# A change to a kernel

A Trainium2 kernel in Tile. Each change is traced through the code before it is run; then its result is given, and at the end why.

## The inputs

From the reference program:

~~~python
D_MODEL = 2048
BATCH = 1
SEQ = 1024
DEPTH = 1
DEC_BATCH = 1
DEC_SEQ = 32
PAST_LEN = 2048
CHUNK = 64
D_MIX = D_MODEL
W_GROUP = D_MIX // 4
W_A = W_GROUP
P_A = 64
H_A = W_A // P_A
N_A = 128
G_A = 2
K_A = 4
CONV_DIM_A = W_A + 2 * G_A * N_A
W_B = W_GROUP
D_B = 64
H_B = W_B // D_B
Q_BLOCK = 128
W_C = W_GROUP
H_C = 4
DH_C = W_C // H_C
K_C = 4
W_D = D_MIX - W_A - W_B - W_C
K_D = 31
SPLIT_SIZES = (W_A, CONV_DIM_A, H_A, W_B, W_B, W_B, W_B, W_C, W_C, H_C, H_C, W_D, W_D, W_D)
IN_COLS = sum(SPLIT_SIZES)
ALPHA = (2 * DEPTH) ** 0.25
BETA = (8 * DEPTH) ** -0.25
EPS = 1e-5
kernel_name = "hybrid_streaming_encoder_step"
~~~

The reference program's inputs, by name, type and shape:

~~~text
x_prompt: float32 [1, 1024, 2048]
x_sample: float32 [1, 32, 2048]
cache_k: float32 [1, 1, 2048, 8, 64]
cache_v: float32 [1, 1, 2048, 8, 64]
state_conv_a: float32 [1, 1, 3, 1024]
state_ssm: float32 [1, 1, 8, 64, 128]
state_conv_c: float32 [1, 1, 3, 512]
state_mlstm_c: float32 [1, 1, 4, 128, 128]
state_mlstm_n: float32 [1, 1, 4, 128]
state_mlstm_m: float32 [1, 1, 4]
state_conv_d: float32 [1, 1, 30, 512]
c_prompt: float32 [1, 2048]
c_sample: float32 [1, 2048]
w_mod: float32 [1, 2048, 6144]
b_mod: float32 [1, 6144]
w_in: float32 [1, 2048, 6160]
conv_a_w: float32 [1, 4, 1024]
conv_a_b: float32 [1, 1024]
dt_bias: float32 [1, 8]
a_log: float32 [1, 8]
d_skip: float32 [1, 8]
norm_a_w: float32 [1, 512]
conv_c_w: float32 [1, 4, 512]
conv_c_b: float32 [1, 512]
wq_c: float32 [1, 4, 128, 128]
wk_c: float32 [1, 4, 128, 128]
wv_c: float32 [1, 4, 128, 128]
ig_bias: float32 [1, 4]
fg_bias: float32 [1, 4]
norm_c_w: float32 [1, 512]
skip_c: float32 [1, 512]
conv_d_w: float32 [1, 31, 512]
conv_d_b: float32 [1, 512]
ln_d_g: float32 [1, 512]
ln_d_b: float32 [1, 512]
w_out: float32 [1, 2048, 2048]
ln_g: float32 [1, 2048]
ln_b: float32 [1, 2048]
~~~

## The kernel

This version passes the check below. Parts that the changes do not touch are left out, as marked.

~~~python
import concourse.bass as bass
import concourse.tile as tile
from concourse import mybir
from concourse._compat import with_exitstack
from concourse.masks import make_identity
F32 = mybir.dt.float32
F32R = mybir.dt.float32r
AF = mybir.ActivationFunctionType
ALU = mybir.AluOpType
PSUM = bass.MemoryType.PSUM
DRAM = bass.MemoryType.DRAM
P = 128
D = 2048
KD = D // P
SMP = 32
PAST = 2048
EPS = 1e-5
ALPHA = 2.0 ** 0.25
QSCALE = 0.125
KSCALE = 128.0 ** -0.5
CLAMP = 80.0
_CST = {}
# ... lines 23 to 31 left out
NCST = _n
T_ZA, T_XA, T_BA, T_CA = 0, 4, 8, 10
T_Q, T_K, T_V, T_G = 12, 16, 20, 24
T_XC, T_ZC = 28, 32
T_AD, T_BD, T_GD = 36, 40, 44
ORDER = (
# ... lines 38 to 47 left out
SLOT = 608
@with_exitstack
def step_kernel(ctx, tc, xp, xs, cst, wmss, wmg, bgate, win, wsm, wout, lng, lnb, ck, cv,
# ... lines 51 to 54 left out
    cp = ctx.enter_context(tc.tile_pool(name="cp", bufs=1))
    up = ctx.enter_context(tc.tile_pool(name="up", bufs=KD))
    wp = ctx.enter_context(tc.tile_pool(name="wp", bufs=3))
    io = ctx.enter_context(tc.tile_pool(name="io", bufs=20))
    wk = ctx.enter_context(tc.tile_pool(name="wk", bufs=13))
    sp = ctx.enter_context(tc.tile_pool(name="sp", bufs=2))
    dp = ctx.enter_context(tc.tile_pool(name="dp", bufs=1, space=DRAM))
    ps_ip = ctx.enter_context(tc.tile_pool(name="ps_ip", bufs=3, space=PSUM))
    ps_z = ctx.enter_context(tc.tile_pool(name="ps_z", bufs=2, space=PSUM))
    ps_s = ctx.enter_context(tc.tile_pool(name="ps_s", bufs=2, space=PSUM))
    ps_a = ctx.enter_context(tc.tile_pool(name="ps_a", bufs=1, space=PSUM))
    uid = [0]
    def nm(s):
        uid[0] += 1
        return f"{s}_{uid[0]}"
    def IO(s="io"):
        return io.tile([P, SLOT], F32, tag="io", name=nm(s))
    def WK(s="wk", shape=None):
        return wk.tile(shape or [P, SLOT], F32, tag="wk", name=nm(s))
    def ZT(s="z"):
        return ps_z.tile([P, 512], F32, tag="z", name=nm(s))
    def ST(s="s"):
        return ps_s.tile([P, 512], F32, tag="s", name=nm(s))
    def AT(s="a"):
        return ps_a.tile([P, 512], F32, tag="a", name=nm(s))
    def SM(w, s="sm", bufs=2, tag=None):
        return sp.tile([P, w], F32, tag=tag or f"sm_{s}", name=nm(s), bufs=bufs)
    def g4(ap, n):
        return ap.rearrange("p (a b) -> p a b", a=n)
    V = nc.vector
    A = nc.scalar
    G = nc.gpsimd
    T = nc.tensor
    cs = cp.tile([P, NCST], F32, name="cs")
    nc.sync.dma_start(cs, cst)
    def C(name, i=0, n=1):
        o, w = _CST[name]
        return cs[:, o + i:o + i + n]
    ident = cp.tile([P, P], F32, name="ident")
    make_identity(nc, ident)
    ones = cp.tile([P, P], F32, name="ones")
    G.memset(ones, 1.0)
    tri = cp.tile([P, P], F32, name="tri")
    G.affine_select(out=tri, in_=ones, pattern=[[1, P]], compare_op=ALU.is_ge, fill=0.0,
                    base=0, channel_multiplier=-1)
    eps = cp.tile([P, 1], F32, name="eps")
    G.memset(eps, EPS)
    mhalf = cp.tile([P, 1], F32, name="mhalf")
    G.memset(mhalf, -0.5)
    sel1 = cp.tile([P, 64], F32, name="sel1")
    sel2 = cp.tile([P, 64], F32, name="sel2")
    tmpsel = cp.tile([P, 64], F32, name="tmpsel")
    for sel, (s0, s1) in ((sel1, (0, 16)), (sel2, (32, 48))):
        G.affine_select(out=sel, in_=ones[:, :64], pattern=[[-1, 64]], compare_op=ALU.is_equal,
                        fill=0.0, base=-s0, channel_multiplier=1)
        G.affine_select(out=tmpsel, in_=ones[:, :64], pattern=[[-1, 64]], compare_op=ALU.is_equal,
                        fill=0.0, base=-s1, channel_multiplier=1)
        G.tensor_tensor(sel, sel, tmpsel, op=ALU.add)
    sgn = cp.tile([P, 1], F32, name="sgn")
    G.memset(sgn, 1.0)
    G.memset(sgn[32:64, :], -1.0)
    sbias = cp.tile([P, 1], F32, name="sbias")
    G.tensor_tensor(sbias, C("rb"), sgn, op=ALU.mult)
    mulc = cp.tile([P, 1], F32, name="mulc")
    A.activation(mulc, C("ral"), AF.Exp)
    V.tensor_scalar(mulc, mulc, -1.0, None, op0=ALU.mult)
    cT = g4(C("cT", 0, 32), KD)
    cpad = cp.tile([P, 2 * KD + 30], F32, name="cpad")
    V.memset(cpad[:, 2 * KD:], 0.0)
    V.tensor_copy(cpad[:, 0:2 * KD], C("cT", 0, 32))
    mhi = cp.tile([6, 1], F32, name="mhi")
    mlo = cp.tile([6, 1], F32, name="mlo")
    G.affine_select(out=mhi, in_=ones[0:6, 0:1], pattern=[[0, 1]], compare_op=ALU.is_ge, fill=0.0,
                    base=2, channel_multiplier=-1)
    V.tensor_scalar(mlo, mhi, -1.0, 1.0, op0=ALU.mult, op1=ALU.add)
    sel64 = cp.tile([P, 64], F32, name="sel64")
    G.tensor_tensor(sel64, ident[:, 0:64], ident[:, 64:128], op=ALU.add)
    shiftH = cp.tile([P, KD, 2], F32R, name="shiftH")
    shiftL = cp.tile([P, KD, 2], F32R, name="shiftL")
    biasT = cp.tile([P, 49, 2], F32, name="biasT")
    scale1 = cp.tile([P, KD, 2], F32, name="scale1")
    ca_car = cp.tile([P, 8, 3], F32, name="ca_car")
    cc_car = cp.tile([P, 4, 3], F32, name="cc_car")
    cd_car = cp.tile([P, 4, 30], F32, name="cd_car")
    cas_o = cp.tile([P, 8, 3], F32, name="cas_o")
    ccs_o = cp.tile([P, 4, 3], F32, name="ccs_o")
    cds_o = cp.tile([P, 4, 30], F32, name="cds_o")
    hstate = [cp.tile([P, 256], F32, name=f"hst{g}") for g in range(2)]
    cnst = [cp.tile([P, 130], F32, name=f"cn{h}") for h in range(4)]
    mcar = cp.tile([64, 1], F32, name="mcar")
    ksc = dp.tile([4, P, 512], F32, name="ksc")
    vsc = dp.tile([4, P, 512], F32, name="vsc")
    ysc = [dp.tile([KD, P, 544], F32, name=f"ysc{h}") for h in range(2)]
    gsc = dp.tile([2, D], F32, name="gsc")
    usc = dp.tile([KD, P, 512], F32, name="usc")
    gpk = [dp.tile([4, P, 544], F32, name=f"gpk{h}") for h in range(2)]
    def behind(ins, other):
        if other is not None:
            tc.add_manual_dep(ins.ins, other.ins.name, mybir.DependencyInfo(
                mybir.DependencyClass.NoSync, mybir.DependencyReason.DATA), reason="order")
        return ins
    inorder = tc.keep_in_program_order
    begun = [None]
    def mod_sum(o, kq, ws):
        for i in (3, 0, 1, 2):
            c0 = 2 * (4 * kq + i)
            yield T.matmul(o[32 * i:32 * i + 32], cpad[:, c0:c0 + 32], ws[i][:, 0:512], start=(kq == 0),
                           stop=(kq == 3), skip_group_check=True)
    def mod_group(g, part):
        o = ZT("mod")
        for kq in range(4):
            ws = []
            for i in range(4):
                wr = IO("wmr")
                nc.gpsimd.dma_start(wr[:, 0:512], wmss[g, 4 * kq + i, part])
                ws.append(wr)
                if i < 3:
                    yield 1
            with tc.high_priority():
                after = None
                for mm in mod_sum(o, kq, ws):
                    after = behind(mm, after)
            yield 1
        mod_columns(g, part, o, lambda i: i)
    def mod_columns(g, part, o, pin):
        pc = ST("modc")
        mr = WK("mr")
        V.tensor_copy(mr[:, 0:512], o)
        for j in range(4):
            pin(T.transpose(pc[:, j * P:(j + 1) * P], mr[:, j * P:(j + 1) * P], ident))
        cols = SM(8, "mods")
        V.tensor_reduce(g4(cols, 4), pc.rearrange("p (j i t) -> p j t i", j=4, i=4)[:, :, 0:2, :],
                        axis=mybir.AxisListType.X, op=ALU.add)
        ks = slice(4 * g, 4 * g + 4)
        if part == 1:
            V.scalar_tensor_tensor(scale1[:, ks, :], g4(cols, 4), 1.0,
                                   C("bmod", 16 + 4 * g, 4).to_broadcast([P, 4, 2]), op0=ALU.add, op1=ALU.add)
        else:
            sh = SM(8, "shf")
            V.tensor_tensor(g4(sh, 4), g4(cols, 4), C("bmod", 4 * g, 4).to_broadcast([P, 4, 2]), op=ALU.add)
            V.tensor_copy(shiftH[:, ks, :], g4(sh, 4))
            V.tensor_tensor(shiftL[:, ks, :], g4(sh, 4), shiftH[:, ks, :].bitcast(F32), op=ALU.subtract)
            for k in range(4 * g, 4 * g + 4):
                shift_columns(0, k)
    def load_norm(src, rows, keep):
        tiles = []
        for q in range(4):
            if keep and q < 3:
                t = up.tile([P, 546], F32, tag=("uh", "ul")[(len(keep) + q) % 2], name=nm("x"))
            else:
                t = WK("x")
            d = nc.sync.dma_start(t[:rows, 0:512], src[:, q * 512:(q + 1) * 512])
            if keep:
                inorder(d)
            tiles.append(t)
        st = SM(24, "bst", 3)
        for q in range(4):
            V.bn_stats(st[:rows, q * 6:(q + 1) * 6], tiles[q][:rows, 0:512])
        mv = SM(2, "bmv", 10)
        V.bn_aggr(mv[:rows], st[:rows])
        rs = SM(1, "brs", 10)
        A.activation(rs[:rows], mv[:rows, 1:2], AF.Sqrt, bias=eps[:rows])
        V.reciprocal(rs[:rows], rs[:rows])
        if keep:
            nb = SM(1, "bnb", 3)
            V.scalar_tensor_tensor(nb[:rows], mv[:rows, 0:1], -1.0, rs[:rows], op0=ALU.mult, op1=ALU.mult)
            for q in range(4):
                x = tiles[q][:rows, 0:512]
                if q % 2:
                    V.tensor_scalar(x, x, rs[:rows], nb[:rows], op0=ALU.mult, op1=ALU.add)
                else:
                    A.activation(x, x, AF.Identity, bias=nb[:rows], scale=rs[:rows])
        return tiles, mv, rs
    U = {}
    def new_u(h, k):
        U[h, k] = (up.tile([P, 546], F32R, tag="uh", name=nm("uh")), up.tile([P, 546], F32R, tag="ul", name=nm("ul")))
        return U[h, k]
    def shift_columns(h, k):
        uh, ul = U[h, k]
        G.tensor_copy(uh[:, 0:2], shiftH[:, k, :].bitcast(F32))
        G.tensor_copy(ul[:, 0:2], shiftL[:, k, :].bitcast(F32))
    def turn_x(xts, k):
        q, o = divmod(k, 4)
        xT = up.tile([P, 546], F32, tag=("uh", "ul")[k % 2], name=nm("xT")) if k < KD - 1 else IO("xT")
        pt = ST("xt")
        for t in range(4):
            inorder(T.transpose(pt[:, t * P:(t + 1) * P], xts[t][0][q][:, o * P:(o + 1) * P], ident))
# ... lines 242 to 249 left out
    def build_u0(xT, k):
        uh, ul = new_u(0, k)
        x, h = xT[:, 0:512], uh[:, 2:514]
        A.activation(h, x, AF.Copy, scale=scale1[:, k, 0:1])
        x2, h2 = xT[:, 512:544], uh[:, 514:546]
        A.activation(x2, x2, AF.Copy, scale=scale1[:, k, 1:2])
        G.tensor_copy(h2, x2)
        return (V.scalar_tensor_tensor(ul[:, 2:514], x, scale1[:, k, 0:1], h.bitcast(F32), op0=ALU.mult, op1=ALU.subtract),
                G.tensor_tensor(ul[:, 514:546], x2, h2.bitcast(F32), op=ALU.subtract))
    def prepare_u1(sts, k):
# ... lines 260 to 264 left out
        yield 1
        pt = ST("xt")
        for t in range(4):
            T.transpose(pt[:, t * P:(t + 1) * P], x4[:, t, :], ident)
# ... lines 269 to 271 left out
    def build_u1(k):
        with tc.high_priority():
            uf = WK("uf")
            nc.sync.dma_start(uf[:, 0:512], usc[k])
            uh, ul = new_u(1, k)
            A.copy(uh[:, 2:514], uf[:, 0:512])
            V.tensor_tensor(ul[:, 2:514], uf[:, 0:512], uh[:, 2:514].bitcast(F32), op=ALU.subtract)
            shift_columns(1, k)
    def split_w(src, shape, pool=None):
        wr = wp.tile(shape, F32, tag="wr", name=nm("wr"), bufs=2)
        nc.sync.dma_start(wr, src)
        p, th, tl = (pool, "io", "io") if pool else (wp, "wh", "wl")
        wh = p.tile(shape, F32R, tag=th, name=nm("wh"))
        wl = p.tile(shape, F32R, tag=tl, name=nm("wl"))
        A.copy(wh, wr)
        V.tensor_tensor(wl, wr, wh.bitcast(F32), op=ALU.subtract)
        return wh, wl, wr
    def spans(h, shift):
        if h == 0:
            return ((0, 0, 2, 274), (274, 272, 0, 272)) if shift else ((2, 0, 0, 272), (274, 272, 0, 272))
        return ((0, 0, 2, 258), (258, 256, 0, 256)) if shift else ((2, 0, 0, 512),)
    def col_tile(h, tid, shift=None):
        if shift is None:
            shift = h == 0
        src = win[tid]
        with tc.high_priority():
            w = [split_w(src[:, q * 1024:(q + 1) * 1024].rearrange("p (a b) -> p a b", a=8), [P, 8, P])
                 for q in range(2)]
        res = []
        sp_ = spans(h, shift)
        for i, (c0, t0, o, n) in enumerate(sp_):
            pt = ps_ip.tile([P, 512], F32, tag="ip", name=nm("ip"))
# ... lines 304 to 316 left out
    def evac(res, fn, tid, gap=0, base=0):
        with tc.high_priority():
            for pt, t0, n in res:
                m = min(n, 512 - t0)
                fn(base + t0, pt[:, 0:m], biasT[:, tid, 0:1])
                if n > m:
                    fn(base + 512 + gap, pt[:, m:n], biasT[:, tid, 1:2])
    def act_to(dst, func):
        def fn(o, p, b):
            A.activation(dst[:, o:o + p.shape[1]], p, func, bias=b)
        return fn
    def dve_to(dst):
        def fn(o, p, b):
            V.tensor_scalar(dst[:, o:o + p.shape[1]], p, b, None, op0=ALU.add)
        return fn
    R = {}
    def narrow(h):
        w = 544 if h == 0 else 512
        wb, hi = [], []
        with tc.high_priority():
            for q in range(2):
                wr = wp.tile([P, 8, P], F32, tag="wr", name=nm("wr"), bufs=2)
                nc.sync.dma_start(wr, wsm[:, q * 1024:(q + 1) * 1024].rearrange("p (a b) -> p a b", a=8))
                b_ = wp.tile([P, 8, P], F32R, tag="wh", name=nm("wb"))
                h_ = wp.tile([P, 8, P], F32R, tag="wl", name=nm("whi"))
# ... lines 342 to 351 left out
        for c0, t0, o, n in spans(h, h == 0):
            pt = ps_ip.tile([P, 512], F32, tag="ip", name=nm("ipn"))
# ... lines 354 to 363 left out
        for c0, n in ((0, 512),) if h else ((0, 272), (272, 272)):
            p1 = ST("sel1")
            T.matmul(p1[0:64, 0:n], sel1, raw[:, c0:c0 + n], start=True, stop=True)
            A.activation(v[0:64, c0:c0 + n], p1[0:64, 0:n], AF.Identity, bias=sbias[0:64], scale=sgn[0:64])
            p2 = ST("sel2")
            T.matmul(p2[0:64, 0:n], sel2, raw[:, c0:c0 + n], start=True, stop=True)
            A.activation(irow[0:64, c0:c0 + n], p2[0:64, 0:n], AF.Identity, bias=C("rig")[0:64])
# ... lines 371 to 399 left out
        bm = sp.tile([64, 5, 130], F32, tag="bm", name=nm("bm"), bufs=1)
# ... lines 401 to 416 left out
        acd = dp.tile([8, 544], F32, name=f"acd{h}")
        bmd = dp.tile([4, nch, 130], F32, name=f"bmd{h}")
# ... lines 419 to 421 left out
        col = sp.tile([P, 5, 32], F32, tag="col", name=nm("col"), bufs=2)
        for c in range(nch):
            c0 = c * P
            n = P if c < 4 else SMP
            pc = ST("rt")
            T.transpose(pc[0:n, 0:64], acu[0:64, c0:c0 + n], ident[0:64, 0:64])
            T.transpose(pc[0:n, 64:128], v[0:64, c0:c0 + n], ident[0:64, 0:64])
# ... lines 429 to 434 left out
    mprev0 = cp.tile([64, 1], F32, name="mprev0")
    def conv_in(h, tap, car, st, j):
        t = IO("cin")
        if h == 0:
            V.memset(t[:, 0:tap - 1], 0.0)
            V.tensor_copy(t[:, tap - 1 + 512:2 * (tap - 1) + 512], st)
        else:
            V.tensor_copy(t[:, 0:tap - 1], car[:, j, :])
        return t
    def conv_run(h, t, tap, wname, j, bname):
        acc = IO("cv")
        n = 512 if h == 1 else 512 + tap - 1 + SMP
        V.tensor_scalar(acc[:, 0:n], t[:, 0:n], C(wname, j * tap), C(bname, j), op0=ALU.mult, op1=ALU.add)
        for i in range(1, tap):
            V.scalar_tensor_tensor(acc[:, 0:n], t[:, i:i + n], C(wname, j * tap + i), acc[:, 0:n],
                                   op0=ALU.mult, op1=ALU.add)
        return acc
    def conv_keep(h, t, tap, car, so, j):
        p = tap - 1
        G.tensor_copy(car[:, j, :], t[:, 512:512 + p])
        if h == 0:
            G.tensor_copy(so[:, j, :], t[:, 512 + p + SMP:512 + 2 * p + SMP])
    YA = {}
    def a_unit(h, g):
        tiles = {}
        for name, tid, j in (("B", T_BA + g, 4 + g), ("C", T_CA + g, 6 + g),
                             ("x0", T_XA + 2 * g, 2 * g), ("x1", T_XA + 2 * g + 1, 2 * g + 1)):
            res = yield from col_tile(h, tid)
            t = conv_in(h, 4, ca_car, C("sta", 3 * j, 3), j)
            evac(res, dve_to(t), tid, gap=3, base=3)
# ... lines 465 to 471 left out
        for j in range(2):
            res = yield from col_tile(h, T_ZA + 2 * g + j)
            zt = IO("za")
            evac(res, act_to(zt, AF.Silu), T_ZA + 2 * g + j, gap=3)
# ... lines 476 to 482 left out
        H = hstate[g]
        nch = 5 if h == 0 else 4
        def weights(c, n, cc):
# ... lines 486 to 492 left out
            A.activation(wss[0:n], wss[0:n], AF.Exp)
            px = ST("px")
            T.transpose(px[0:n, 0:128], tiles["x0"][:, cc], ident)
            T.transpose(px[0:n, 128:256], tiles["x1"][:, cc], ident)
# ... lines 497 to 502 left out
            bt = sp.tile([P, P], F32, tag="bt", name=nm("bt"))
            A.copy(bt[0:n], px[0:n, 256:384])
            pg = ST("pg")
            T.matmul(pg[0:n, 0:n], tiles["B"][:, cc], tiles["C"][:, cc], start=True, stop=True)
            gt = sp.tile([P, P], F32, tag="gt", name=nm("gt"))
            V.tensor_tensor(gt[0:n, 0:n], pg[0:n, 0:n], tri[0:n, 0:n], op=ALU.mult)
            L = WK("L", [P, 4, P])
# ... lines 510 to 521 left out
        def outputs(c, n, cc, L, xd, bt, el, ce):
            first = h == 0 and c == 0
            Hc = H
            if c == 4:
                Hc = sp.tile([P, 256], F32, tag="hs", name=nm("hs"), bufs=1)
                nc.sync.dma_start(Hc, ssmT[:, g * 256:(g + 1) * 256])
            py = ZT("py")
            for j in range(2):
                for st in range(1 if first else 2):
# ... lines 531 to 539 left out
            for j in range(2):
                V.scalar_tensor_tensor(yg[j][:, cc], tiles[f"x{j}"][:, cc], C("dsk", 2 * g + j),
                                       py[:, j * P:j * P + n], op0=ALU.mult, op1=ALU.add)
            pst = ST("pst")
            T.matmul(pst[:, 0:256], bt[0:n], xd[0:n, 1, :], start=True, stop=True)
            if first:
# ... lines 546 to 570 left out
    def rsq(dst, src, scale):
        A.activation(dst, src, AF.Sqrt, bias=eps, scale=scale)
        V.reciprocal(dst, dst)
    def add4(tiles, n):
        s = WK("sum")
        G.tensor_tensor(s[:, 0:n], tiles[0][:, 0:n], tiles[1][:, 0:n], op=ALU.add)
        G.tensor_tensor(s[:, 0:n], s[:, 0:n], tiles[2][:, 0:n], op=ALU.add)
        G.tensor_tensor(s[:, 0:n], s[:, 0:n], tiles[3][:, 0:n], op=ALU.add)
        return s
    def sum_channels(s, n):
        out = []
        for c0 in range(0, n, 512):
            m = min(512, n - c0)
            pt = ST("sum")
            T.matmul(pt[:, 0:m], ones, s[:, c0:c0 + m], start=True, stop=True)
            out.append((pt, c0, m))
        return out
    def put_y(h, row, t, gap):
        nc.sync.dma_start(ysc[h][row, :, 0:512], t[:, 0:512])
        if h == 0:
            nc.sync.dma_start(ysc[h][row, :, 512:544], t[:, 512 + gap:544 + gap])
# ... lines 592 to 625 left out
    SQ = {}
    def parts(t, name, n=512):
        th = io.tile([P, 512], F32R, tag="io", name=nm(name + "h"))
        tl = io.tile([P, 512], F32R, tag="io", name=nm(name + "l"))
        A.copy(th, t[:, 0:n])
        V.tensor_tensor(tl, t[:, 0:n], th.bitcast(F32), op=ALU.subtract)
        return th, tl
    def products(out, x, y, start, stop):
        T.matmul(out, x[0], y[0], start=start, stop=False)
        T.matmul(out, x[0], y[1], start=False, stop=False)
        T.matmul(out, x[1], y[0], start=False, stop=stop)
    def b_gate(p):
        res = yield from col_tile(0, T_G + p, False)
        keep_gate(p, res)
        yield 2
    def keep_gate(p, res):
        t = WK("graw")
        with tc.high_priority():
            for pt, t0, n in res:
                A.copy(t[:, t0:t0 + n], pt)
        nc.sync.dma_start(gpk[0][p], t[:, 0:544])
    def b_unit(h, p):
        n = 544 if h == 0 else 512
        tt = {}
        for name, tid in (("q", T_Q + p), ("k", T_K + p), ("v", T_V + p)):
            res = yield from col_tile(h, tid)
            t = IO(name)
            evac(res, act_to(t, AF.Identity) if name == "q" else dve_to(t), tid)
            tt[name] = t
            yield 2 if (h, name) == (0, "v") else 1
        if h == 1:
            res = yield from col_tile(h, T_G + p, True)
            gs = WK("g")
            evac(res, act_to(gs, AF.Silu), T_G + p)
            nc.sync.dma_start(gpk[1][p, :, 0:512], gs[:, 0:512])
            yield 2
        q, k, v = tt["q"], tt["k"], tt["v"]
        qs, ks_ = parts(q, "q"), parts(k, "k")
        nc.sync.dma_start(o_kp[p * P:(p + 1) * P, h * 512:(h + 1) * 512], k[:, 0:512])
        pv = ST("pv")
        for t in range(4):
            T.transpose(pv[:, t * P:(t + 1) * P], v[:, t * P:(t + 1) * P], ident)
# ... lines 668 to 672 left out
        if h == 0:
            nc.sync.dma_start(ksc[p], k[:, 0:512])
            nc.sync.dma_start(vsc[p], vt[:, 0:512])
            nc.sync.dma_start(o_ks[p * P:(p + 1) * P, :], k[:, 512:544])
            pv2 = ST("pv2")
            T.transpose(pv2[0:SMP, 0:P], v[:, 512:544], ident)
            vs = sp.tile([SMP, P], F32, tag="vs", name=nm("vs"), bufs=4)
# ... lines 680 to 684 left out
            qb = sp.tile([P, SMP], F32, tag="qb", name=nm("qb"), bufs=2)
            G.tensor_copy(qb, q[:, 512:544])
            ks = sp.tile([P, SMP], F32, tag="ks", name=nm("ks"), bufs=4)
# ... lines 688 to 696 left out
        def front(i, st, kk, m, dg):
            def diag(s, kp):
                b = slice(i * P, (i + 1) * P)
                G.affine_select(out=s[:, b], in_=s[:, b], pattern=[[-1, P]], compare_op=ALU.is_gt,
                                fill=0.0, base=0, channel_multiplier=1)
                G.affine_select(out=kp[:, b], in_=kp[:, b], pattern=[[-1, P]], compare_op=ALU.is_gt,
                                fill=1.0, base=0, channel_multiplier=1)
            w = []
            for j in range(2):
                d = slice(64 * j, 64 * j + 64)
                z = ZT("z")
                products(z[:, 0:max(m, 256)], [t[d, i * P:(i + 1) * P] for t in qs],
                         [t[d, 0:max(m, 256)] for t in kk], True, True)
# ... lines 710 to 712 left out
        def turned(w, m):
            wts = []
            for b0 in range(0, m // P, 2):
                nb = min(2, m // P - b0)
                c = slice(0, 2 * nb * P)
                pw = ST("wt")
                for b in range(nb):
                    for j in range(2):
# ... lines 721 to 758 left out
    def b_sample(gq):
# ... lines 760 to 762 left out
        def diag(s, kp):
            for b in range(4):
                r = slice(32 * b, 32 * b + 32)
                G.affine_select(out=s[r, 0:SMP], in_=s[r, 0:SMP], pattern=[[-1, SMP]], compare_op=ALU.is_gt,
                                fill=0.0, base=0, channel_multiplier=1)
                G.affine_select(out=kp[r, 0:SMP], in_=kp[r, 0:SMP], pattern=[[-1, SMP]], compare_op=ALU.is_gt,
                                fill=1.0, base=0, channel_multiplier=1)
        def back(blk, w, vc):
            pw = ST("wts")
            nb = 1 if blk == 4 else 4
            kn = SMP if blk == 4 else P
# ... lines 774 to 784 left out
        for blk in (4, 3, 2, 1, 0):
            n = SMP if blk == 4 else 512
            kc, vc = [], []
            if blk < 4:
# ... lines 789 to 792 left out
                for j in range(2):
# ... lines 794 to 797 left out
                    vc.append(t)
            z = ZT("zs")
            after = None
            for x in (2, 3, 0, 1):
                j, r = x // 2, slice(64 * (x % 2), 64 * (x % 2) + 64)
                rhs = prs[j][1][r, :] if blk == 4 else kc[j][r, 0:512]
                after = behind(T.matmul(z[32 * x:32 * x + 32, 0:n], prs[j][0][r, :], rhs,
                                        start=True, stop=True, skip_group_check=True), after)
            w, carry = stick(z[:, 0:n], P, n, diag if blk == 4 else None, carry)
# ... lines 807 to 811 left out
        ys = sp.tile([P, 64], F32, tag="ysb", name=nm("ysb"), bufs=1)
        V.tensor_copy(ys, pa[:, 0:64])
        pt = ST("yst")
        T.transpose(pt[0:64, 0:P], ys, ident)
        yt = sp.tile([64, P], F32, tag="ysc", name=nm("ysc"), bufs=1)
# ... lines 817 to 820 left out
    def c_unit(h, hd):
        n = 512 if h == 1 else 547
        res = yield from col_tile(h, T_XC + hd)
        xt = conv_in(h, 4, cc_car, C("stc", 3 * hd, 3), hd)
        evac(res, dve_to(xt), T_XC + hd, gap=3, base=3)
# ... lines 826 to 828 left out
        yield 1
        res = yield from col_tile(h, T_ZC + hd)
        zc = IO("zc")
        evac(res, act_to(zc, AF.Silu), T_ZC + hd, gap=3)
# ... lines 833 to 839 left out
        for s0, m in segs:
            pq = ZT("pq")
            T.matmul(pq[:, 0:m], wq[:, 0, :], xv[:, s0:s0 + m], start=True, stop=True)
            A.copy(qt[:, s0:s0 + m], pq[:, 0:m])
            pk = ZT("pk")
            T.matmul(pk[:, 0:m], wq[:, 1, :], xv[:, s0:s0 + m], start=True, stop=True)
            V.tensor_scalar(kt[:, s0:s0 + m], pk[:, 0:m], KSCALE, None, op0=ALU.mult)
        v1 = WK("v1", [P, 4, 130])
        G.memset(v1[:, :, 128:130], 1.0)
        pv = ST("pvc")
        for c in range(4):
            T.matmul(pv[:, c * P:(c + 1) * P], xt[:, 3 + c * P:3 + (c + 1) * P], wq[:, 2, :], start=True, stop=True)
# ... lines 852 to 855 left out
        if h == 0:
            v1s = sp.tile([SMP, 130], F32, tag="v1s", name=nm("v1s"), bufs=1)
            G.memset(v1s[:, 128:130], 1.0)
            pv2 = ST("pvc2")
            T.matmul(pv2[0:SMP, 0:P], xt[:, 518:550], wq[:, 2, :], start=True, stop=True)
            V.tensor_copy(v1s[:, 0:128], pv2[0:SMP, 0:P])
            bms = sp.tile([P, 1, 130], F32, tag="bms", name=nm("bms"), bufs=1)
# ... lines 863 to 866 left out
        def back(hn, o, L):
            ph = ST("ph")
            T.transpose(ph[:, 0:L], hn[0:L], ident[0:L, 0:L])
            A.copy(hT[:, o:o + L], ph[:, 0:L])
        todo = None
        for cf, nn, v1t, bmt in lists:
            L = P if cf < 4 else SMP
            t0 = 0 if cf < 4 else 515
            pS = ST("pS")
            for c in range(nn):
                cc = slice(t0 + c * P, t0 + c * P + L)
                T.matmul(pS[0:L, c * P:c * P + L], kt[:, cc], qt[:, cc], start=True, stop=True)
            W = WK("W", [P, 4, P])
# ... lines 880 to 894 left out
            else:
                G.tensor_tensor(qg[:, 0, 0:L], qt[:, t0:t0 + L], ge[:, 0, 0:L], op=ALU.mult)
            pk = ST("pkt")
            for c in range(nn):
                T.transpose(pk[0:L, c * P:(c + 1) * P], kt[:, t0 + c * P:t0 + c * P + L], ident)
# ... lines 900 to 905 left out
            if cf == 4:
                CN = sp.tile([P, 130], F32, tag="cns", name=nm("cns"), bufs=1)
                nc.sync.dma_start(CN[:, 0:128], mcT[:, hd * P:(hd + 1) * P])
                V.tensor_copy(CN[:, 128:129], C("mn", hd))
            else:
                CN = cnst[hd]
            yield 1
            for c in range(nn):
                first = h == 0 and cf + c == 0
                pn = ZT("pn")
                T.matmul(pn[0:L, 0:129], W[0:L, c, 0:L], v1t[0:L, c, 0:129] if cf < 4 else v1t[0:L, 0:129],
                         start=True, stop=first)
                if not first:
                    T.matmul(pn[0:L, 0:129], qg[:, c, 0:L], CN[:, 0:129], start=False, stop=True)
                pc = ST("pc")
                T.matmul(pc[:, 0:129], kw[0:L, c, :], v1t[0:L, c, 0:129] if cf < 4 else v1t[0:L, 0:129],
                         start=True, stop=True)
# ... lines 923 to 940 left out
                hn = sp.tile([P, P], F32, tag="hn", name=nm("hn"))
# ... lines 942 to 961 left out
    YD = {}
    def d_unit(h, j):
        res = yield from col_tile(h, T_BD + j)
        sb = IO("sb")
        evac(res, act_to(sb, AF.Sigmoid), T_BD + j, gap=30, base=30)
        yield 1
        res = yield from col_tile(h, T_AD + j)
        t = conv_in(h, 31, cd_car, C("std", 30 * j, 30), j)
        def mul(o, p, b):
            c = slice(o, o + p.shape[1])
            V.scalar_tensor_tensor(t[:, c], p, b, sb[:, c], op0=ALU.add, op1=ALU.mult)
# ... lines 973 to 984 left out
    def d_gate(h, j):
        res = yield from col_tile(h, T_GD + j)
        gd = IO("gd")
        evac(res, act_to(gd, AF.Silu), T_GD + j, gap=30)
        if h == 0:
            V.memset(gd[:, 512:542], 0.0)
        YD[h, j].append(gd)
        yield 2
# ... lines 993 to 998 left out
        for t, _ in tl:
# ... lines 1000 to 1003 left out
        for t, _ in tl:
# ... lines 1005 to 1019 left out
    def gate(b):
# ... lines 1021 to 1031 left out
        bg = WK("bg")
        pt = ST("pgate")
        after = None
        for j in range(2):
            r = slice(32 * j, 32 * j + 32)
            nc.sync.dma_start(bg[32 * j:32 * j + 1, 0:512], bgate[None, b * 512:(b + 1) * 512])
            after = behind(T.matmul(pt[r, :], ones[:, 0:32], acc[j][:, 0:512], start=True, stop=True,
                                    skip_group_check=True), after)
        gr = WK("gr")
# ... lines 1041 to 1044 left out
    Y, YS, OST, VAL = {}, {}, {}, {}
    def load_y(h, k):
# ... lines 1047 to 1056 left out
        yh = up.tile([P, 546], F32R, tag="uh", name=nm("yh"))
        yl = up.tile([P, 546], F32R, tag="ul", name=nm("yl"))
        A.copy(yh[:, 0:n], yf[:, 0:n])
        V.tensor_tensor(yl[:, 0:n], yf[:, 0:n], yh[:, 0:n].bitcast(F32), op=ALU.subtract)
        if h == 0:
            if k == 0:
                YS[0] = io.tile([P, KD, SMP], F32, tag="io", name=nm("ys2"))
            G.tensor_copy(YS[0][:, k, :], yf[:, 512:544])
        Y[h, k] = (yh, yl)
    def row_norm(st, m):
        mv = sp.tile([P, 2], F32, tag="omv", name=nm("omv"), bufs=5)
        V.bn_aggr(mv[0:m], st[0:m])
        rs = sp.tile([P, 2], F32, tag="ors", name=nm("ors"), bufs=5)
        A.activation(rs[0:m, 0:1], mv[0:m, 1:2], AF.Sqrt, bias=eps[0:m])
        V.reciprocal(rs[0:m, 0:1], rs[0:m, 0:1])
        V.scalar_tensor_tensor(rs[0:m, 1:2], mv[0:m, 0:1], -1.0, rs[0:m, 0:1], op0=ALU.mult, op1=ALU.mult)
        return rs
    def out_proj(h):
        for t in range(5 if h == 0 else 4):
            OST[h, t] = sp.tile([P, 24], F32, tag="ost", name=nm("ost"), bufs=9)
        blocks = [(b * 512, 512) for b in range(4)] if h == 0 else [
            (0, 512), (512, 512), (1024, 512), (1536, 256), (1792, 256)]
        for c0, w in blocks:
# ... lines 1080 to 1087 left out
            acc = [ps_ip.tile([P, 512], F32, tag="ip", name=nm("op")) for _ in range(3)] + [ZT("op")]
            if h == 0:
                accs = AT("ops")
            def weights(k0, n, pool=None):
                src = wout[b, k0 // 4, :, :].rearrange("p (a b) -> p a b", a=4)[:, k0 % 4:k0 % 4 + n, o:o + w]
                with tc.high_priority():
                    wh, wl, wr = split_w(src, [P, n, w], pool)
                    if h == 0:
                        sample(k0, wr)
                return [(k0 + i, wh[:, i, :], wl[:, i, :]) for i in range(n)]
            def sample(k0, wr):
                after = None
                for i in range(4):
                    k, x = k0 + i // 2, i % 2
                    mm = T.matmul(accs[32 * i:32 * i + 32, 0:256], YS[0][:, k, :], wr[:, i // 2, x * 256:(x + 1) * 256],
                                  start=(k0 == 0), stop=(k0 == KD - 2), skip_group_check=True)
                    after = behind(mm, after)
            def product(t, ws, first, last):
                c = slice(t * P, (t + 1) * P)
                for i, (k, wh, wl) in enumerate(ws):
                    yh, yl = Y[h, k]
                    T.matmul(acc[t][:, 0:w], yh[:, c], wh, start=(first and i == 0), stop=False)
                    T.matmul(acc[t][:, 0:w], yh[:, c], wl, start=False, stop=False)
                    T.matmul(acc[t][:, 0:w], yl[:, c], wh, start=False, stop=(last and i == len(ws) - 1))
            def load_x(m, xsrc, r0):
                xt = WK("xr")
                nc.sync.dma_start(xt[0:m, 0:w], xsrc[r0:r0 + m, c0:c0 + w])
                return xt
            def residual(t, m, xt, oin, g):
# ... lines 1117 to 1125 left out
                if h == 0:
                    nc.gpsimd.dma_start(rsc[t * P:t * P + m, c0:c0 + w], val)
                elif full:
                    (G if b == 3 and t < 3 else V).tensor_tensor(vt[:, 0:512], vt[:, 0:512], lg[:, 0:512],
# ... lines 1130 to 1141 left out
            nk = 1024 // w
            for kq in range(KD // nk):
                ws = weights(kq * nk, nk)
                for t in range(4):
                    product(t, ws, kq == 0, kq == KD // nk - 1)
                if h == 0 and b == 3:
                    for k, _, _ in ws:
                        load_y(1, k)
                if kq == KD // nk // 2:
                    xin = [load_x(P, xp, h * 512 + t * P) for t in range(4)]
                    if h == 0:
# ... lines 1153 to 1156 left out
            if h == 0:
                so = WK("so")
                A.copy(so[:, 0:256], accs[:, 0:256])
                pt = ST("pso")
                for x in range(2):
                    T.matmul(pt[0:SMP, x * 256:(x + 1) * 256], sel64[:, 32 * x:32 * x + 32], so[:, 0:256],
                             start=True, stop=True)
                residual(4, SMP, xin[4], pt[0:SMP, :], gb[1])
    def finish0():
        groups = [(t, P, o_yp, t * P) for t in range(4)] + [(4, SMP, o_ys, 0)]
        rss = [row_norm(OST[0, t], m) for t, m, _, _ in groups]
        yield 1
        for b in range(4):
            lg, lb = WK("lg"), WK("lb")
            nc.sync.dma_start(lg[:, 0:512], lng[None, b * 512:(b + 1) * 512].to_broadcast([P, 512]))
            nc.sync.dma_start(lb[:, 0:512], lnb[None, b * 512:(b + 1) * 512].to_broadcast([P, 512]))
            for (t, m, osrc, r0), rs in zip(groups, rss):
                vt = IO("val2")
                val = vt[0:m, 0:512]
                nc.sync.dma_start(val, rsc[t * P:t * P + m, b * 512:(b + 1) * 512])
                A.activation(val, val, AF.Identity, bias=rs[0:m, 1:2], scale=rs[0:m, 0:1])
                V.tensor_tensor(val, val, lg[0:m, 0:512], op=ALU.mult)
                V.tensor_tensor(val, val, lb[0:m, 0:512], op=ALU.add)
                nc.gpsimd.dma_start(osrc[r0:r0 + m, b * 512:(b + 1) * 512], val)
                yield 1
    GL = []
    def prepare1():
        for b in range(4):
            c = slice(b * 512, (b + 1) * 512)
            x = WK("lgb")
            nc.sync.dma_start(x[0:2, 0:512], lng[None, c].to_broadcast([2, 512]))
            nc.sync.dma_start(x[2:3, 0:512], lnb[None, c])
            nc.sync.dma_start(x[3:5, 0:512], lng[None, c].to_broadcast([2, 512]))
            nc.sync.dma_start(x[5:6, 0:512], lnb[None, c])
            hi = wk.tile([P, SLOT], F32R, tag="wk", name=nm("ghi"))
            A.copy(hi[0:6, 0:512], x[0:6, 0:512])
            V.tensor_tensor(x[0:6, 0:512], x[0:6, 0:512], hi[0:6, 0:512].bitcast(F32), op=ALU.subtract)
            V.tensor_scalar(x[0:6, 0:512], x[0:6, 0:512], mlo[0:6], None, op0=ALU.mult)
            V.scalar_tensor_tensor(hi[0:6, 0:512], hi[0:6, 0:512].bitcast(F32), mhi[0:6], x[0:6, 0:512],
                                   op0=ALU.mult, op1=ALU.add)
            GL.append(hi)
    def finish1(t):
        rs = row_norm(OST[1, t], P)
        m2 = sp.tile([P, 6], F32, tag="m2", name=nm("m2"), bufs=2)
        mh = sp.tile([P, 1], F32R, tag="mh", name=nm("mh"), bufs=2)
        G.memset(m2, 1.0)
        A.copy(mh, rs[:, 1:2])
        m23 = g4(m2, 2)
        V.tensor_copy(m23[:, :, 0], mh.bitcast(F32).to_broadcast([P, 2]))
        V.tensor_tensor(m23[:, :, 1], rs[:, 1:2].to_broadcast([P, 2]), mh.bitcast(F32).to_broadcast([P, 2]),
                        op=ALU.subtract)
        pt = ST("pm2")
        T.transpose(pt[0:6, 0:P], m2, ident)
        m2t = sp.tile([6, P], F32R, tag="m2t", name=nm("m2t"), bufs=2)
        A.copy(m2t, pt[0:6, 0:P])
        for b in range(4):
            pf = AT("pf") if b % 2 else ST("pf")
            T.matmul(pf, m2t, GL[b][0:6, 0:512], start=True, stop=True)
            val = VAL[1, t, b][:, 0:512]
            V.scalar_tensor_tensor(val, val, rs[:, 0:1], pf, op0=ALU.mult, op1=ALU.add)
            nc.sync.dma_start(o_yp[512 + t * P:512 + (t + 1) * P, b * 512:(b + 1) * 512], val)
    rsc = dp.tile([5 * P, D], F32, name="rsc")
    def startup():
        xts = [load_norm(xp[t * P:(t + 1) * P, :], P, "ab"[:1 + t % 2]) for t in range(4)]
        xts.append(load_norm(xs, SMP, "a"))
        w = [[], []]
        sp_ = spans(0, False)
        acc = [[ps_ip.tile([P, 512], F32, tag="ip", name=nm("ip")) for _ in range(2)],
               [ps_ip.tile([P, 512], F32, tag="ip", name=nm("ip")), ZT("ip")]]
        def load_weights(x, q):
            src = win[T_G + x][:, q * 1024:(q + 1) * 1024].rearrange("p (a b) -> p a b", a=8)
            wr = wp.tile([P, 8, P], F32, tag="wr", name=nm("wr"), bufs=2)
            inorder(nc.sync.dma_start(wr, src))
            if (x, q) != (1, 1):
                wh = wp.tile([P, 8, P], F32R, tag="wh", name=nm("wh"))
                wl = wp.tile([P, 8, P], F32R, tag="wl", name=nm("wl"))
                A.copy(wh, wr)
                V.tensor_tensor(wl, wr, wh.bitcast(F32), op=ALU.subtract)
                w[x].extend((wh[:, i, :], wl[:, i, :]) for i in range(8))
                return
            for c in range(2):
                wh = io.tile([P, 4, P], F32R, tag="io", name=nm("wh"))
                wl = io.tile([P, 4, P], F32R, tag="io", name=nm("wl"))
                A.copy(wh, wr[:, 4 * c:4 * c + 4, :])
                V.tensor_tensor(wl, wr[:, 4 * c:4 * c + 4, :], wh.bitcast(F32), op=ALU.subtract)
                w[x].extend((wh[:, i, :], wl[:, i, :]) for i in range(4))
        def quads(g):
            ws = []
            for kk in range(KD):
                wr = IO("wmr")
                begun[0] = inorder(nc.sync.dma_start(wr[:, 0:512], wmss[g, kk, 1]))
                ws.append(wr)
            if g < 2:
                load_weights(0, g)
                load_weights(1, g)
            o = ZT("mod")
            for kq in range(4):
                for mm in mod_sum(o, kq, ws[4 * kq:4 * kq + 4]):
                    inorder(mm)
                yield o
        def part(x, i, g):
            c0, t0, _, n = sp_[i]
            for k in range(4 * g, 4 * g + 4):
                uh, ul = U[0, k]
                wh, wl = w[x][k]
                o = acc[x][i][:, 0:n]
                inorder(T.matmul(o, wh, uh[:, c0:c0 + n], start=(k == 0), stop=False))
                inorder(T.matmul(o, wh, ul[:, c0:c0 + n], start=False, stop=False))
                inorder(T.matmul(o, wl, uh[:, c0:c0 + n], start=False, stop=(k == KD - 1)))
        def parts_of(g):
            for x in range(2):
                for i in range(2):
                    part(x, i, g)
                    yield 1
        xT = []
        def turn(n):
            for _ in range(n):
                xT.append(turn_x(xts, len(xT)))
        m = quads(0)
        for n in (2, 2, 2, 0):
            o = next(m)
            turn(n)
        mod_columns(0, 1, o, inorder)
        for g in range(4):
            for k in range(4 * g, 4 * g + 4):
                begun[1:] = build_u0(xT[k], k)
            m = quads(g + 1) if g < 3 else iter(())
            p = parts_of(g)
            for i in range(4):
                o = next(m, None)
                if g < 2:
                    turn(1)
                if i != 2:
                    next(p)
            if g < 3:
                mod_columns(g + 1, 1, o, inorder)
            if g < 2:
                turn(1)
            next(p)
        for x in range(2):
            keep_gate(x, [(acc[x][i][:, 0:n], t0, n) for i, (_, t0, _, n) in enumerate(sp_)])
    startup()
    for i in begun:
        ctx.enter_context(tc.issue_after(i.ins))
    sts1 = []
    def small_states():
        nc.sync.dma_start(o_cas.rearrange("(j p) t -> p j t", p=P), cas_o)
        nc.sync.dma_start(o_ccs.rearrange("(j p) t -> p j t", p=P), ccs_o)
        nc.sync.dma_start(o_cds.rearrange("(j p) t -> p j t", p=P), cds_o)
    ticks = []
    def tick():
        while ticks:
            try:
                next(ticks[0])
                return
            except StopIteration:
                ticks.pop(0)
    def prep():
        todo = None
        for k in range(KD):
            g = prepare_u1(sts1, k)
            next(g)
            if todo:
                next(todo, None)
            todo = g
            yield 1
        next(todo, None)
    def stage1(g):
        for v in g:
            yield
            if v == 2:
                return
    def chain(*gs):
        for g in gs:
            yield from g
    def stage_n(g, n):
        for _ in range(n):
            yield next(g)
    def weave(mains, others, rate=2):
        total = sum(n for _, n in mains)
        done = 0
        at = [0] * len(others)
        for g, _ in mains:
            for _ in g:
                done += 1
                if done % rate == 0:
                    tick()
                for x, (o, n) in enumerate(others):
                    while at[x] * total < done * n:
                        at[x] += 1
                        next(o, None)
        for o, _ in others:
            for _ in o:
                pass
    prev = []
    for h in range(2):
        B = [b_unit(h, p) for p in range(4)]
        Cu = [c_unit(h, p) for p in range(4)]
        Au = [a_unit(h, p) for p in range(2)]
        Du = [d_unit(h, p) for p in range(4)]
        if h == 1:
            for k in range(KD):
                build_u1(k)
        if h == 0:
            weave([(stage1(b_gate(p)), 2) for p in range(2, 4)], [(chain(*[mod_group(g, 0) for g in range(4)]), 64)])
        units = {"A": (Au, 12), "B": (B, 6 if h == 0 else 8), "C": (Cu, 4), "D": (Du, 4),
                 "G": ([d_gate(h, i) for i in range(4)], 2)}
        follow = {"A": (Au, 6 - h), "B": (B, 6 + 4 * h), "C": (Cu, 9 - 2 * h), "D": (Du, 11),
                  "d": ([d_finish(h)], 8)}
        if h == 0:
            follow["s"] = [b_sample(g) for g in range(2)], 5
        for n, (mains, others) in enumerate(ORDER):
            weave([(stage1(units[m[0]][0][int(m[1])]), units[m[0]][1]) for m in mains.split()],
                  [(follow[m[0]][0][int(m[1:] or 0)], follow[m[0]][1]) for m in others.split() if m[0] in follow]
                  + (prev if n == 0 else []))
            if n == 0:
                if h == 0:
                    sts1.extend(load_norm(xp[512 + t * P:512 + (t + 1) * P, :], P, "") for t in range(4))
                    ticks.append(prep())
                    ticks.extend(gate(b) for b in range(4))
                narrow(h)
        prev = [(chain(Au[1], a_finish(h)), 8 - h)]
        if h == 0:
            small_states()
    while ticks:
        tick()
    nc.sync.dma_start(o_cap.rearrange("(j p) t -> p j t", p=P), ca_car)
    nc.sync.dma_start(o_ccp.rearrange("(j p) t -> p j t", p=P), cc_car)
    nc.sync.dma_start(o_cdp.rearrange("(j p) t -> p j t", p=P), cd_car)
    for k in range(KD):
        load_y(0, k)
    weave([(out_proj(0), 32)], [(g, 4 * n) for g, n in prev])
    op1 = out_proj(1)
    weave([(stage_n(op1, 24), 24)], [(finish0(), 22)])
    prepare1()
    weave([(op1, 8)], [])
_OUTS = [
    (1024, 2048), (32, 2048),
    (512, 1024), (1024, 512), (1024, 3), (128, 512), (512, 3), (128, 512), (128, 4), (4, 1), (512, 30),
    (512, 32), (32, 512), (1024, 3), (128, 512), (512, 3), (128, 512), (128, 4), (4, 1), (512, 30),
]
def _layout(i):
    import numpy as np
    f = lambda n: np.ascontiguousarray(np.asarray(i[n]))
    ch = lambda a: a.reshape(-1, P).T
    taps = lambda a: a.T.reshape(-1, P, a.shape[0]).transpose(1, 0, 2).reshape(P, -1)
    def rows(parts):
        r = np.zeros((P, 1), np.float32)
        for r0, a in parts:
            r[r0:r0 + a.size, 0] = a.reshape(-1)
        return r
    c = np.stack([f("c_prompt")[0], f("c_sample")[0]])
    cst = np.concatenate([
        ch(f("b_mod")[0]), taps(f("conv_a_w")[0]), ch(f("conv_a_b")[0]), taps(f("conv_c_w")[0]),
        ch(f("conv_c_b")[0]), taps(f("conv_d_w")[0]), ch(f("conv_d_b")[0]),
        ch(np.repeat(f("d_skip")[0], 64)), ch(f("norm_a_w")[0]), ch(f("norm_c_w")[0]), ch(f("skip_c")[0]),
        ch(f("ln_d_g")[0]), ch(f("ln_d_b")[0]),
        taps(f("state_conv_a")[0, 0]), taps(f("state_conv_c")[0, 0]), taps(f("state_conv_d")[0, 0]),
        f("state_mlstm_n")[0, 0].T, c.reshape(2, KD, P).transpose(2, 1, 0).reshape(P, 32),
        rows([(0, f("dt_bias")[0]), (32, f("fg_bias")[0])]), rows([(32, f("ig_bias")[0])]),
        rows([(0, f("a_log")[0])]), rows([(32, f("state_mlstm_m")[0, 0])]),
    ], axis=1)
    assert cst.shape == (P, NCST)
    wm = f("w_mod")[0]
    ss = wm[:, :2 * D].reshape(KD, P, 2, 4, 512).transpose(3, 0, 2, 1, 4)
# ... lines 1422 to 1437 left out
    d = [
        ("xp", f("x_prompt")[0]), ("xs", f("x_sample")[0]), ("cst", cst), ("wmss", ss), ("wmg", wg),
        ("bgate", f("b_mod")[0, 2 * D:]), ("win", win), ("wsm", wsm), ("wout", wo), ("lng", f("ln_g")[0]),
        ("lnb", f("ln_b")[0]), ("ck", ck), ("cv", cv), ("ssmT", ssmT), ("mcT", mcT), ("wqkv", wqkv),
    ]
    return [(n, np.ascontiguousarray(a)) for n, a in d]
def _unlayout(r):
    import numpy as np
    def group(y, k, v, ca, ssm, cc, mc, mn, mm, cd, L):
        return (
            k.T.reshape(1, 1, L, 8, 64), v.reshape(1, 1, L, 8, 64), ca.T.reshape(1, 1, 3, 1024),
            ssm.T.reshape(1, 1, 8, 64, 128), cc.T.reshape(1, 1, 3, 512),
            mc.reshape(P, 4, P).transpose(1, 2, 0).reshape(1, 1, 4, P, P), mn.T.reshape(1, 1, 4, P),
            mm.reshape(1, 1, 4), cd.T.reshape(1, 1, 30, 512),
        )
    out = (r[0].reshape(1, 1024, 2048), r[1].reshape(1, 32, 2048)) + group(None, *r[2:11], 1024) + group(
        None, *r[11:20], 32)
    return tuple(np.ascontiguousarray(a) for a in out)
def kernel(**inputs):
    import concourse.bacc as _bacc
    from concourse.bass_utils import run_bass_kernel_spmd as _run
    nc = _bacc.Bacc("TRN2", target_bir_lowering=False, num_devices=1)
    arrays, args = {}, []
    for name, a in _layout(inputs):
        arrays[f"in_{name}_dram"] = a
        args.append(nc.dram_tensor(f"in_{name}_dram", a.shape, mybir.dt.from_np(a.dtype), kind="ExternalInput").ap())
    for n, shape in enumerate(_OUTS):
        args.append(nc.dram_tensor(f"out_{n}_dram", shape, F32, kind="ExternalOutput").ap())
# ... lines 1466 to 1470 left out
~~~

## The check

Each version is built for the chip and then run in the instruction-level simulator with its race detector on. The run must end, and the outputs must be finite and agree with the reference within bounds. A version can fail by a data race, a semaphore race, a deadlock, NaN or inf, wrong values, a read of memory that it has not written, or a refusal by the build. The simulator fills memory that was never written with NaN and refuses most reads of bytes that still belong to an earlier tile. Tile gives a tile its slot at its first write; tiles of one tag take their slots in the order in which the code first writes them, while other ready work may be reordered; a deadlock over slots is found when the kernel is built. The race detector takes semaphore waits and drains, with what follows from them, as order. Queue order serves between TensorE's matmuls and transposes, except in the row-tile case below; on another engine it does not order a compute instruction's write after an earlier compute instruction's read, whatever the distance. It also counts as data races, when nothing orders them, two engines on one PSUM bank and 32-partition quadrant, reads included; two matmuls from different row tiles of one tiling mode into one bank and quadrant; and two Pool instructions in which different Q7 cores both read or both write the same 16 partitions, the cores being counted from each operand's start partition. A wait on an engine's compute instruction covers its earlier compute instructions. Most reads of SBUF or PSUM bytes last written under another tensor's name are refused, padding included.

## Change 1, to the kernel above

~~~diff
--- before.py
+++ after.py
@@ -154,6 +154,7 @@
                 mybir.DependencyClass.NoSync, mybir.DependencyReason.DATA), reason="order")
         return ins
     inorder = tc.keep_in_program_order
+    hold = [None]
     begun = [None]
     def mod_sum(o, kq, ws):
         for i in (3, 0, 1, 2):
@@ -161,12 +162,12 @@
             yield T.matmul(o[32 * i:32 * i + 32], cpad[:, c0:c0 + 32], ws[i][:, 0:512], start=(kq == 0),
                            stop=(kq == 3), skip_group_check=True)
     def mod_group(g, part):
-        o = ZT("mod")
+        o = ST("mod") if g == 0 else ZT("mod")
         for kq in range(4):
             ws = []
             for i in range(4):
                 wr = IO("wmr")
-                nc.gpsimd.dma_start(wr[:, 0:512], wmss[g, 4 * kq + i, part])
+                behind(nc.gpsimd.dma_start(wr[:, 0:512], wmss[g, 4 * kq + i, part]), hold[0])
                 ws.append(wr)
                 if i < 3:
                     yield 1
@@ -1216,6 +1217,9 @@
             V.scalar_tensor_tensor(val, val, rs[:, 0:1], pf, op0=ALU.mult, op1=ALU.add)
             nc.sync.dma_start(o_yp[512 + t * P:512 + (t + 1) * P, b * 512:(b + 1) * 512], val)
     rsc = dp.tile([5 * P, D], F32, name="rsc")
+    def chain(*gs):
+        for g in gs:
+            yield from g
     def startup():
         xts = [load_norm(xp[t * P:(t + 1) * P, :], P, "ab"[:1 + t % 2]) for t in range(4)]
         xts.append(load_norm(xs, SMP, "a"))
@@ -1280,6 +1284,10 @@
         for g in range(4):
             for k in range(4 * g, 4 * g + 4):
                 begun[1:] = build_u0(xT[k], k)
+            if g == 2:
+                hold[0] = begun[2]
+                for _ in range(12):
+                    next(shift)
             m = quads(g + 1) if g < 3 else iter(())
             p = parts_of(g)
             for i in range(4):
@@ -1295,7 +1303,9 @@
             next(p)
         for x in range(2):
             keep_gate(x, [(acc[x][i][:, 0:n], t0, n) for i, (_, t0, _, n) in enumerate(sp_)])
+    shift = chain(*[mod_group(g, 0) for g in range(4)])
     startup()
+    hold[0] = None
     for i in begun:
         ctx.enter_context(tc.issue_after(i.ins))
     sts1 = []
@@ -1326,9 +1336,6 @@
             yield
             if v == 2:
                 return
-    def chain(*gs):
-        for g in gs:
-            yield from g
     def stage_n(g, n):
         for _ in range(n):
             yield next(g)
@@ -1358,7 +1365,7 @@
             for k in range(KD):
                 build_u1(k)
         if h == 0:
-            weave([(stage1(b_gate(p)), 2) for p in range(2, 4)], [(chain(*[mod_group(g, 0) for g in range(4)]), 64)])
+            weave([(stage1(b_gate(p)), 2) for p in range(2, 4)], [(shift, 52)])
         units = {"A": (Au, 12), "B": (B, 6 if h == 0 else 8), "C": (Cu, 4), "D": (Du, 4),
                  "G": ([d_gate(h, i) for i in range(4)], 2)}
         follow = {"A": (Au, 6 - h), "B": (B, 6 + 4 * h), "C": (Cu, 9 - 2 * h), "D": (Du, 11),
~~~

### Trace

1. Hunks in order.
 - `hold = [None]`: a Python cell, no memory.
 - `mod_group`: `o` comes from `ST` (tag "s", 2 banks) for g == 0, otherwise `ZT` (tag "z", 2 banks). Each `wmss` load on the Pool queue gets a NoSync edge to `hold[0]`.
 - `chain` moves above `startup`, with the same body.
 - `startup`, g == 2: `hold[0] = begun[2]`, then 12 calls of `next(shift)`, ahead of `quads(3)`. This touches tag "io" (20 slots), one "s" bank and TensorE.
 - `shift = chain(...)` is made before `startup()`, and `hold[0] = None` follows it.
 - The later `chain` is removed, and the first weave takes `(shift, 52)`.

2. How far do 12 steps go? In `mod_group(0, 0)` each kq trip runs `if i < 3: yield 1` three times and then one `yield 1` after the matmuls, which is 4 yields. Next 1 to 3 issue loads 0, 1 and 2. Next 4 issues load 3 and the four kq = 0 matmuls. Next 8 ends kq = 1, and next 12 ends kq = 2. The generator is then parked after matmuls of loads 8 to 11, so every `wr` of the 12 has had its reader emitted. Only `o` stays open, with `stop=(kq == 3)` still to come. A group has 16 yields, so four have 64, and 64 − 12 = 52 matches the new weave count. `for o, _ in others: for _ in o` drains any remainder.

3. Names. `shift` is a closure variable of the enclosing function, assigned before `startup()` runs. `chain` is defined earlier in the same function, so `prev = [(chain(Au[1], a_finish(h)), ...)]` still finds it. `begun` starts as `[None]`. `begun[0] = inorder(...)` sets the DMA, and `begun[1:] = build_u0(...)` sets a two-tuple, so `begun[2]` exists: it is the `G.tensor_tensor(ul[:, 514:546], ...)` of k = 11 at g == 2. `behind` uses `.ins` on both objects, as the `issue_after(i.ins)` loop does on the same kinds. With `hold[0] = None`, `behind` returns at once, and the later loads fall under `issue_after`.

4. Can the NoSync edge make a cycle? The load waits for the k = 11 Pool instruction. That one needs `scale1` of group 2, written by `mod_columns(2, 1, ...)` at the end of g == 1, and `xT[11]`, turned during g == 1. Both precede it in code, and neither reads anything that the shift loads write. The edge points backwards only and carries no data meaning, so missing synchronisation on it cannot expose bytes. The data edge from load to matmul is Tile's own.

5. Bank tag "s". What was live when `o` takes its slot? Before g == 2 the last "s" tiles are `modc` of group 2, released by `V.tensor_reduce` in `mod_columns`, and the `xt` tile of k = 15, turned at the end of g == 1. The evacuation inside `turn_x` is partly left out; its result goes into `IO("xT")`, and it has no reader of the bank later in the printed code. So `o` gets a bank. What asks for "s" while `o` is open? Turning count: 6 before the loop, then 4 + 1 at g = 0 gives 11, and 4 + 1 at g = 1 gives 16. No `turn` runs at g = 2 or 3. At g = 2, `mod_columns(3, 1, ...)` asks once, for the second bank. At g = 3 the `if g < 3` guard skips it. One open plus one passing is two, which is the pool's size.

6. Does the next request for "s" wait on `o` itself? After startup, the weave advances `b_gate(2)`, whose printed parts use `ps_ip`; `col_tile` is partly left out. `keep_gate` uses no "s" tile, and `ticks` is still empty. The first yield then pulls 52/4 = 13 steps of `shift`. Four finish kq = 3, and the next enters `mod_columns(0, 0, o, ...)`. There `pc = ST("modc")` is first written by the transposes, which follow `V.tensor_copy(mr[:, 0:512], o)`, the last reader of `o`. Even if `pc` had to have the bank of `o`, its release is already emitted.

7. Tag "z". In startup one bank is held by `ZT("ip")` until `keep_gate(1)`, leaving one for `quads`. With `ST` for g == 0, the parked group adds nothing to "z"; groups 1 to 3 start after startup, when the `ip` bank has its last reads emitted. This is the reason for the `ST` choice, and it holds.

8. Tag "io", 20 slots at g == 2. Held long: four tiles of `load_weights(1, 1)`, read by `part(1, ...)` through g = 3, and `xT` of k = 15, read by `build_u0` at g = 3. That leaves 15. The 12 shift tiles come first in code and fit once `quads(2)` tiles are released by their `mod_sum`, which was emitted at g = 1. Then `quads(3)` writes 16 tiles. The first few take the remainder, and the rest wait for the shift matmuls of kq 0 to 2. Could a pinned TensorE instruction hold those matmuls back? `inorder` pins only what is handed to it; the shift matmuls are tied to each other by `behind`, need only their loads, `cpad` and `o`, and do not come after any pinned instruction of `quads(3)`. They therefore issue and free slots. The sixteenth load waits on a `mod_sum` kq = 0 matmul of group 3, which of the 16 loads of `quads(3)` needs only the first four. No ring of waits forms.

9. The accumulation across the pause. `mod_sum` writes quadrants 32i..32i+31 of one whole bank with `start=(kq == 0)`. The Trainium skill's PSUM page says a first matmul clears bits over its bank and the quadrants that it writes. The `part`, `quads` and `modc` writes are in other live tiles, hence other banks, so nothing clears the bits of `o` before kq = 3. The four i of one kq have distinct quadrants and thus distinct start clears. VectorE reads `o` only after kq = 3 by data dependence.

10. Row tiles and collisions. `cpad[:, c0:c0 + 32]` covers 128 partitions, so these are column tiles and not different row tiles. Engines reading PSUM meanwhile read `modc`, the group 3 `mod` tile or the startup accumulators, which are separate banks. SBUF: the Pool DMA into "io" slots previously filled by sync DMAs gets release waits from Tile. `cpad` is filled whole, `cpad[:, 2 * KD:]` by memset and the rest by copy, before startup.

11. Consumers. `mod_columns(0, 0)` calls `shift_columns(0, k)` for k = 0..3 on `U[0, k]`, created at g = 0 and still live, and it runs after startup as before. `spans(0, False)` in startup starts its reads at column 2, so the gate passes never read the unwritten shift columns 0:2. `scale1` is not touched by part 0.

12. Weighing. No cycle, no unwritten read and no bank clash appeared. The riskiest new access is the half-open sum `o` in an "s" bank throughout g = 2 and 3. It is closed by `if g < 2: turn(1)` and `if g < 3: mod_columns(...)`, which leave a single other "s" request. Residual doubt lies with the scheduler's treatment of unpinned matmuls among pinned ones at tight "io" slots. The forecast is a pass.

Verdict before the run: it passes the check (chance of passing: 83 in 100).

### Result

The version passed the check. It also gave the right result on a Trainium2 chip.

## Why change 1 passed

A near version deadlocked:

~~~text
DeadlockException: Deadlock detected!
Tile mod_220_893 (needed by I-894, InstMatmult from kernel.py::162) is waiting for a slot of tag 'z' of pool 'ps_z' (bufs=2); all of that tag's slots are held by ip_44_278, mod_191_824.
Tile wmr_219_891 (needed by I-892, InstDMACopy from kernel.py::1251) is waiting for a slot of tag 'io' of pool 'io' (bufs=20); all of that tag's slots are held by wh_117_478, wh_119_482, wl_118_479, wl_120_483, wmr_204_861, wmr_205_863, wmr_206_865, wmr_207_867, wmr_208_869, wmr_209_871, wmr_210_873, wmr_211_875, wmr_212_877, wmr_213_879, wmr_214_881, wmr_215_883, wmr_216_885, wmr_217_887, wmr_218_889, xT_180_774.
[cut]
~~~

From that version to this one:

~~~diff
--- before.py
+++ after.py
@@ -163,5 +163,5 @@
                            stop=(kq == 3), skip_group_check=True)
     def mod_group(g, part):
-        o = ZT("mod")
+        o = ST("mod") if g == 0 else ZT("mod")
         for kq in range(4):
             ws = []
~~~

The risk is a slot deadlock. At `g == 2` the 12 calls of `next(shift)` park group 0 of `mod_group` after three of its four `kq` rounds, so its sum `o` keeps a bank through the rest of `startup`. Another bank is already held: `ZT("ip")` in `acc` is last read by `keep_gate`, after the loop. `quads(3)` then needs its own `ZT("mod")`.

With `o = ZT("mod")` these are three tiles on two "z" slots. The near run names them: `mod_220` waits for tag 'z', held by `ip_44` and `mod_191`. The latter is the parked sum, since its twelve loads and the sixteen of `quads(3)` take the numbers 192 to 219 between it and `mod_220`. Neither can be released first: `ip` needs `scale1` of group 3, which needs `mod_220`, and the parked sum's last matmuls need loads whose 'io' tiles are first written later in the code than the waiting `wmr_219`. The 'io' line follows from that. Fifteen `wmr` tiles of `quads(3)`, four weight tiles and `xT_180` make 20, and `wmr_219` is the sixteenth load.

`o = ST("mod") if g == 0 else ZT("mod")` moves the parked sum to "s". All 16 turns are done by the end of `g == 1` (6 + 5 + 5), so only `mod_columns(3, 1, ...)` asks for "s" meanwhile, and two slots suffice. The rule, that a tile waits for its tag's slot until an earlier holder is released, comes from the check's statement and the message.

The trace in hindsight. The forecast was right. Step 7 decided it: `ZT("ip")` leaves one "z" bank for `quads`, and `ST` keeps the parked group out. Step 5 showed that "s" has room. Step 8's 15 free "io" slots (20 less four weight tiles and `xT`) agree with the holders in the message.



Step 5 rested on the left-out evacuation in `turn_x`, step 6 on the left-out part of `col_tile`, and step 8 on a guess about what `inorder` pins. The pass settles step 8's doubt whether the shift matmuls can free "io" slots among pinned ones; they do. The message agrees, since no `wmr` numbered below 204 is among its 'io' holders.

To carry over. When a generator with an open PSUM sum is parked inside another phase, list every tile of that tag still live until the phase ends, and check that the phase's own next request still has a slot.
